# A change to a kernel

A Trainium2 kernel in raw Bass. Each change is traced through the code before it is run; then its result is given, and at the end why.

## The inputs

From the reference program:

~~~python
D_MODEL = 1024
BATCH = 1
SEQ = 512
DEPTH = 1
DEC_BATCH = 8
DEC_SEQ = 1
PAST_LEN = 4096
PAGE_SIZE = 128
PLE_DIM = 256
A_WIDTH = D_MODEL
A_GROUPS = 8
A_GROUP_DIM = A_WIDTH // A_GROUPS
A_CHUNK = 128
GLA_HEADS = 4
GLA_DK = D_MODEL // 2 // GLA_HEADS
GLA_DV = D_MODEL // GLA_HEADS
GLA_RANK = 16
GLA_TAU = 16.0
GLA_CHUNK = 16
PEER_HEADS = 8
PEER_NKEYS = 128
PEER_N = PEER_NKEYS * PEER_NKEYS
PEER_DKEY = 256
PEER_TOPK = 16
PEER_BLOCK = 128
DEEPNORM_ALPHA = (2.0 * DEPTH) ** 0.25
DEEPNORM_BETA = (8.0 * DEPTH) ** -0.25
LN_EPS = 1e-5
IN_SIZES = (A_WIDTH, A_WIDTH, GLA_HEADS * GLA_DK, GLA_HEADS * GLA_DK, GLA_HEADS * GLA_DV, GLA_HEADS * GLA_DV, GLA_RANK, D_MODEL, D_MODEL)
IN_COLS = sum(IN_SIZES)
kernel_name = 'hybrid_gmlp_gla_peer_decoder_step'
_drawn_inputs = setup_inputs
def setup_inputs(seed: int = 0) -> dict:
    key = jax.random.key(seed)
    ks = jax.random.split(key, 32)
    def nrm(k, shape, scale):
        return jax.random.normal(k, shape, jnp.float32) * scale
    return {
        'x_prompt': nrm(ks[0], (BATCH, SEQ, D_MODEL), 1.0),
        'x_sample': nrm(ks[1], (DEC_BATCH, DEC_SEQ, D_MODEL), 1.0),
        'state_gla': nrm(ks[2], (DEPTH, DEC_BATCH, GLA_HEADS, GLA_DK, GLA_DV), 0.5),
        'p_prompt': nrm(ks[3], (DEPTH, BATCH, SEQ, PLE_DIM), 1.0),
        'p_sample': nrm(ks[4], (DEPTH, DEC_BATCH, DEC_SEQ, PLE_DIM), 1.0),
        'w_in': nrm(ks[5], (DEPTH, D_MODEL, IN_COLS), D_MODEL ** -0.5),
        'w_s': nrm(ks[6], (DEPTH, A_GROUPS, A_CHUNK, A_CHUNK), A_CHUNK ** -0.5),
        'b_s': 1.0 + nrm(ks[7], (DEPTH, A_GROUPS, A_CHUNK), 0.1),
        'ln_v_g': 1.0 + nrm(ks[8], (DEPTH, A_WIDTH), 0.05),
        'ln_v_b': nrm(ks[9], (DEPTH, A_WIDTH), 0.02),
        'w_gk': nrm(ks[10], (DEPTH, GLA_RANK, GLA_HEADS * GLA_DK), GLA_RANK ** -0.5),
        'b_gk': nrm(ks[11], (DEPTH, GLA_HEADS * GLA_DK), 0.1),
        'gla_norm_g': 1.0 + nrm(ks[12], (DEPTH, GLA_DV), 0.05),
        'w_br_a': nrm(ks[13], (DEPTH, A_WIDTH, D_MODEL), A_WIDTH ** -0.5),
        'w_br_b': nrm(ks[14], (DEPTH, GLA_HEADS * GLA_DV, D_MODEL), (GLA_HEADS * GLA_DV) ** -0.5),
        'w_o': nrm(ks[15], (DEPTH, D_MODEL, D_MODEL), DEEPNORM_BETA * D_MODEL ** -0.5),
        'ln1_g': 1.0 + nrm(ks[16], (DEPTH, D_MODEL), 0.05),
        'ln1_b': nrm(ks[17], (DEPTH, D_MODEL), 0.02),
        'peer_wq': nrm(ks[18], (DEPTH, D_MODEL, PEER_HEADS * PEER_DKEY), D_MODEL ** -0.5),
        'peer_keys': nrm(ks[19], (DEPTH, PEER_HEADS, 2, PEER_NKEYS, PEER_DKEY // 2), (PEER_DKEY // 2) ** -0.5),
        'peer_u': nrm(ks[20], (DEPTH, PEER_N, D_MODEL), D_MODEL ** -0.5),
        'peer_v': nrm(ks[21], (DEPTH, PEER_N, D_MODEL), DEEPNORM_BETA),
        'ln2_g': 1.0 + nrm(ks[22], (DEPTH, D_MODEL), 0.05),
        'ln2_b': nrm(ks[23], (DEPTH, D_MODEL), 0.02),
        'w_pe': nrm(ks[24], (DEPTH, PLE_DIM, D_MODEL), PLE_DIM ** -0.5),
        'w_pg': nrm(ks[25], (DEPTH, D_MODEL, D_MODEL), D_MODEL ** -0.5),
    }
def setup_inputs(seed=0):
    import zlib
    import numpy as np
    out = dict(_drawn_inputs(seed))
    spreads = {}
    factors = {'ln_v_b': 2.857, 'ln2_b': 3.224}
    for name, (base, spread) in spreads.items():
        noise = np.random.default_rng([zlib.crc32(name.encode()), seed]).standard_normal(out[name].shape)
        drawn = base * np.exp(spread * noise) if base else spread * noise
        out[name] = __import__('jax').numpy.asarray(drawn.astype(out[name].dtype))
    for name, factor in factors.items():
        out[name] = (out[name] * factor).astype(out[name].dtype)
    return out
~~~

## The kernel

This version passes the check below. Parts that the changes do not touch are left out, as marked.

~~~python
import math
from contextlib import ExitStack
import concourse.bass as bass
from concourse import mybir
F32 = mybir.dt.float32
U32 = mybir.dt.uint32
ALU = mybir.AluOpType
ACT = mybir.ActivationFunctionType
AX = mybir.AxisListType
D = 1024
T, S = 512, 8
N = T + S
NT = T // 128
KC = D // 128
G = 8
H, DK, DV, RANK = 4, 128, 256, 16
PH, NK, TOPK = 8, 128, 16
SLOTS = PH * TOPK
EPS = 1e-5
# ... lines 20 to 31 left out
ITERS = NT * PH
UB, VB = 6, 8
LAG = 4
LATE, END = 15, ITERS - 1
FIRST_SUMS = {(1, 3): 0, (1, 6): 4, (1, 10): 8, (1, 15): 12}
FIRST_V = {divmod(k - 3, TOPK): k for k in range(VB)} | {(1, k + 1): k for k in range(VB, 12)} | {(1, k + 2): k for k in (12, 13)} | {
# ... lines 38 to 43 stand in the diff
def group(j):
    return 0 if j < 2 else 1
def rows(j):
    return 128 if j < NT else S
def cols(j):
    return slice(128 * j, 128 * j + rows(j))
# ... lines 50 to 114 left out
def spread_over(events, first, last):
# ... lines 116 to 118 left out
    for e in events:
        at = start + min(int(run / total * n), n - 1)
# ... lines 121 to 123 left out
def turn(g, name, j):
    return [("job", g, name, half, j) for half in range(2)]
# ... lines 126 to 131 left out
def choices_at():
# ... lines 133 to 136 left out
    for r in range(1, ITERS):
        if divmod(r, PH) in DENSE:
# ... lines 139 to 149 left out
        else:
            put(choice(*divmod(r, PH)), r - 3, (0, 2, 6, 10, 13, 14, 16, 18, 20))
    for m, at in enumerate(DENSE):
# ... lines 153 to 158 stand in the diff
    wq = [("job", 0, "wq", i, j) for j in TILES[0] for i in range(PH)]
    first, second = choice(0, 0), choice(0, 1)
    out = mixers(0) + wo[0] + x1[0] + wo[1][:2] + turn(0, "t1", 0) + wq[:1] + first[:2] + wq[1:2] + first[2:4]
# ... lines 162 to 176 left out
    for at, events in takes.items():
        behind[at] = events + behind.get(at, [])
    for j, at in REST_AT.items():
# ... lines 180 to 184 left out
    for part, e in enumerate(x1[1]):
        behind[-1, 6 + 2 * part] = [e] + behind.get((-1, 6 + 2 * part), [])
    choices = choices_at()
    for n in range(-1, ITERS + 2):
        for k in range(TOPK if n <= ITERS else LAG):
# ... lines 190 to 205 left out
            if n in range(ITERS) and k == (0 if n == 1 else 1):
                out.append(("gelu", n))
            if n in range(ITERS) and k == (1 if n == 1 else 3):
                out.append(("weights", n))
# ... lines 210 to 227 stand in the diff
ACT_DONE = {e: n + 1 for n, e in enumerate(e for e in JOB if e[2] not in ON_DVE)}
DVE_DONE = {e: n + 1 for n, e in enumerate(e for e in JOB if e[2] in ON_DVE)}
JOB_AT = list(JOB)
BANKS = 3
FIRST = 32 - S
HELD_BLOCKS = [("wo", i, half) for i in range(2) for half in range(2)] + [("wq", 0, 0), ("wq", 0, 1), ("wq", 1, 0), ("wq", 3, 1)]
HELD_FROM = {("job", 0, "va", i, 1): i for i in range(4)}
HELD_FROM.update({("job", 0, "ua", 3, 1): 4, ("job", 0, "ga", 3, 1): 5, ("job", 0, "z", 1, 1): 6, ("job", 0, "bra", 3, 1): 7})
def stream_of(g):
    names = ("q", "k", "v", "r", "gb", "va", "brb", "ua", "ga", "bra") if g else ("q", "k", "v", "r", "gb", "brb", "va", "ua", "ga", "bra")
    order = [(name, 2 if name in ("q", "k") else 4) for name in names]
# ... lines 239 to 245 left out
def last_job(b):
    return max(n for e, n in JOB.items() if e[1:3] == b[:2] and e[3] // (2 if b[1] in ("wo", "wq") else 1) == b[2])
def numbers(keys):
    return {k: n for n, k in enumerate(keys)}
# ... lines 250 to 256 stand in the diff
    before = k // 2 + 1 if n == SAMPLE_DOTS_AT + 1 else S if n > SAMPLE_DOTS_AT else 0
    return n * TOPK + k + before
def u_sample(b):
    return U_SAMPLE + 3 * b
def v_number(n, k):
    before = 4 * (1 + k // 8) if n == SAMPLE_SUMS_AT - 1 else S if n >= SAMPLE_SUMS_AT else 0
    return n * TOPK + k + before
def v_sample(b):
    return V_SAMPLE + b % 4 + 12 * (b // 4)
def places(first, total, more, until={}):
    free, out, uses, holder = list(range(first)), [], {}, {}
    for m in range(total):
        free = [slot for slot in more.get(m, []) + free if m < until.get(slot, total)]
        slot = free.pop(0)
# ... lines 271 to 276 left out
EARLY = [UB + 2, UB + 3]
U_PLACE = places(UB, u_number(ITERS - 1, TOPK - 1) + 1, {EARLY_FROM: EARLY, U_LATE: [UB, UB + 1]},
                 {slot: EARLY_TO for slot in EARLY})
# ... lines 280 to 287 stand in the diff
    with ExitStack() as ctx:
        def sem(name):
            return ctx.enter_context(nc.semaphore(name))
        def tensor(name, shape, dt=F32):
            return ctx.enter_context(nc.sbuf_tensor(name, shape, dt))
        WORDS = 51944
        base = -(-nc.sbuf_base // 32) * 32
# ... lines 295 to 297 left out
        def at(off, *shape, dtype=F32):
# ... lines 299 to 310 left out
        O_RING = room(RING * 2048)
# ... lines 312 to 315 left out
        x1 = at(O_X1, NT + 1, D)
        O_LNA = room(2 * D)
        lna_g, lna_b = at(O_LNA, D), at(O_LNA + D, D)
        ln2g, ln2b = lna_g, lna_b
# ... lines 320 to 326 left out
        vbuf = [take(D) for _ in range(VB)]
# ... lines 328 to 331 left out
        wpadV = [take(PAIR, 32) for _ in range(2)]
        Q = [take(PH, 256) for _ in range(2)]
# ... lines 334 to 337 left out
        O_X, O_QK, O_R = room(TW), room(TW), room(TW)
# ... lines 339 to 341 left out
        O_L = room(2592)
# ... lines 343 to 350 left out
        mask, ones = take(128), take(128)
        aP = take(128)
        assert place[0] == WORDS, place[0]
        wpg = [at(O_RING, KC, 512), at(O_QK, KC, 512)]
        sg, pT, p_read = at(O_RING + 4096, D), at(O_RING + 5120, 2, 128), at(O_RING + 5376, 2, 128)
        wpe = at(O_X, 2, D)
        x2T = at(O_L, KC, 128)
# ... lines 358 to 362 left out
        vbuf.append(at(O_WS, D))
        ubuf += [at(O_WS + D + D * i, D) for i in range(2)]
        vbuf += ubuf
# ... lines 366 to 371 stand in the diff
            return Q[j % 2][:, h, :] if j < NT else qS[:, h, :]
        ident = tensor("ident", [128, 128])
# ... lines 374 to 387 left out
        bn, mv = ([tensor(f"{n}{i}", [128, *shape]) for i in range(2)] for n, shape in (("bn", (2, 6)), ("mv", (2,))))
        sd, rs = ([tensor(f"{n}{i}", [128, 1]) for i in range(2)] for n in ("sd", "rs"))
# ... lines 390 to 396 left out
        dg, bs0 = tensor("dg", [S, G, S]), tensor("bs0", [1, G, S])
        qpad = tensor("qpad", [128, S, S])
# ... lines 399 to 404 stand in the diff
        blk_in = [sem(f"blk_in{i}") for i in range(RING)]
        held_in = [sem(f"held_in{i}") for i in range(len(HELD))]
        lnv_in, ln1_in, ln2_in, keys_in = (sem(n) for n in ("lnv_in", "ln1_in", "ln2_in", "keys_in"))
        xr_in = [sem(f"xr_in{j}") for j in range(NT + 1)]
        wpg_in, wpe_in, pt_in, pt_ok = sem("wpg_in"), sem("wpe_in"), sem("pt_in"), sem("pt_ok")
        s0_in, s0_out = [sem(f"s0_in{i}") for i in range(2)], [sem(f"s0_out{i}") for i in range(2)]
        const_ok, cst_v, pool_chain, act_chain, dve_chain = (sem(n) for n in (
            "const_ok", "cst_v", "pool_chain", "act_chain", "dve_chain"))
        pj_done, pj_act, pj_dve = sem("pj_done"), sem("pj_act"), sem("pj_dve")
        soft_part, mid_ok, fac_ok, ent_ok, e_ok, qk_ok = (sem(n) for n in (
            "soft_part", "mid_ok", "fac_ok", "ent_ok", "e_ok", "qk_ok"))
        clear_ok = sem("clear_ok")
        att_ok, s_ok, ms_ok, sdo_ok, on_ok, kpad_ok, qpad_ok, s0_new = (sem(n) for n in (
            "att_ok", "s_ok", "ms_ok", "sdo_ok", "on_ok", "kpad_ok", "qpad_ok", "s0_new"))
        var_ok, sd_ok, vn_ok, m_ok, x1_ok, x2_ok = (sem(n) for n in ("var_ok", "sd_ok", "vn_ok", "m_ok", "x1_ok", "x2_ok"))
        varr_ok, sdr_ok, nmr_ok, qn_ok, qt_done, qt_ok, s_done, sc_ok, exp_in, exp_ok, route_ok, idxv_ok = (sem(n) for n in (
            "varr_ok", "sdr_ok", "nmr_ok", "qn_ok", "qt_done", "qt_ok", "s_done", "sc_ok", "exp_in", "exp_ok", "route_ok", "idxv_ok"))
        u_in = [sem(f"u_in{i}") for i in range(len(ubuf))]
        v_in = [sem(f"v_in{i}") for i in range(len(vbuf))]
# ... lines 424 to 432 stand in the diff
                if s >= RING:
                    sp.wait_ge(pj_done, last_job(STREAM[s - RING]) + 1)
# ... lines 435 to 451 left out
            def store_rows():
                for j in range(NT - 1):
                    natural_order = y_all[cols(j), :].rearrange("(j c i) d -> c j i d", j=4, c=4)
# ... lines 455 to 479 left out
            for e in PLAN:
                if e in HELD_FROM:
                    m = HELD_FROM[e]
                    name, i, half = HELD_BLOCKS[m]
# ... lines 484 to 487 left out
                if e[0] == "job":
# ... lines 489 to 527 left out
                    if e[2:4] == ("pe", 3):
                        j = e[4]
                        i = REST[j]
                        if i + 1 < len(rest_order):
                            sp.wait_ge(pt_ok, i + 1)
# ... lines 533 to 546 stand in the diff
                        sp.wait_ge(vn_ok, j + 1)
                        sp.dma_start(cv_p if j == 3 else cv_s, values(j)[0:rows(j)]).then_inc(cv_out, 16)
                    if j == 1:
# ... lines 550 to 553 left out
                        sp.wait_ge(vn_ok, j + 1)
                        load_rows(ln1_g, ln1_b, ln1_in)
            sp.wait_ge(stp_out, 16)
# ... lines 557 to 564 stand in the diff
            pool.memset(ones, 1.0).then_inc(const_ok, 1)
            pool.memset(qpad[:, :, :], 0.0).then_inc(const_ok, 1)
            pool.iota(iotau[:, :], pattern=[[1, TOPK]], base=0, channel_multiplier=0).then_inc(pool_chain, 1)
# ... lines 568 to 573 left out
            def gather_u(m, rows_of):
                slot, _, held_by = U_PLACE[m]
# ... lines 576 to 581 left out
            def gather_v(m, rows_of):
                slot, _, held_by = V_PLACE[m]
# ... lines 584 to 589 left out
            for n in range(-1, ITERS + 2):
# ... lines 591 to 601 left out
                for k in range(TOPK if n <= ITERS else LAG):
# ... lines 603 to 610 left out
                    if (m, i) == (0, 0):
                        pool.wait_ge(pj_done, JOB["job", 0, "wo", 3, 1] + 1)
                    if i == 0:
                        pool.wait_ge(idxv_ok, m // 2 + 1)
# ... lines 615 to 623 stand in the diff
                chain[0] += 1
                ins.then_inc(act_chain, 1)
                act.wait_ge(act_chain, chain[0])
            def evacuate(e):
                _, g, name, i, c = e if len(e) == 5 else (*e, None)
                ng = NG[g]
                src = PJ[:, JOB[e] % BANKS, :]
                act.wait_ge(pj_done, JOB[e] + 1)
                if name == "low":
                    act.activation(gkl[:, 0:ng], src[0:RANK, 0:ng], ACT.Copy).then_inc(pj_act, 1)
                elif name == "decay":
                    act.activation(logT[:, i, 0:ng], src[:, 0:ng], ACT.Identity, bias=bgk[:, i:i + 1]).then_inc(pj_act, 1)
# ... lines 636 to 666 left out
                elif name == "att":
                    act.wait_ge(att_ok, 2 * c + i + 1)
                    act.activation(knat, src[:, 256:512].rearrange("p (a b) -> p a b", a=2), ACT.Copy).then_inc(pj_act, 1)
# ... lines 670 to 672 left out
                elif name == "sk":
                    act.activation(knatS, src[0:S, :].rearrange("p (a b) -> p a b", a=H), ACT.Copy).then_inc(pj_act, 1)
                elif name == "os":
                    head_outputs(NT, i, 1, S, src)
                elif name in ("normv", "norm1", "norm2"):
                    dst = (lna_g, lna_b)[i][:, 512 * c:512 * c + 512]
                    act.activation(dst, src, ACT.Copy).then_inc(pj_act, 1)
                elif name in ("t1", "t2"):
# ... lines 681 to 686 stand in the diff
                    act.activation(sg[0:p, 256 * i:256 * i + 256], src[0:p, 0:256], ACT.Sigmoid).then_inc(pj_act, 1)
            def soft_logs(g):
                act.wait_ge(pj_act, ACT_DONE["job", g, "decay", H - 1])
# ... lines 690 to 717 left out
            def route(j, h, part):
# ... lines 719 to 722 left out
                elif part == 1:
                    act.wait_ge(nmr_ok, r + 1)
                    for i in range(2):
                        half = q[:, 128 * i:128 * i + 128]
# ... lines 727 to 736 left out
            def take_scores(j, h):
# ... lines 738 to 741 left out
                act.activation(scores, R[:, 256:512].rearrange("p (a b) -> p a b", a=2), ACT.Copy).then_inc(sc_ok, 1)
            def spread(m):
                act.wait_ge(w_ok, m + 1)
                if m >= 2:
                    act.wait_ge(v_used, v_number(2 * m - 3, TOPK - 1) + 1)
                act.wait_ge(clear_ok, 2)
                for j in range(4):
                    b = slice(32 * j, 32 * j + 32)
                    dst = wpadV[m % 2].rearrange("p a b -> p (a b)").rearrange("p (c x) -> p c x", c=4)
# ... lines 751 to 756 stand in the diff
                if i:
                    act.wait_ge(pj_done, JOB["job", 1, "pe", 3, list(REST)[i - 1]] + 1)
                if j == NT:
                    act.activation(pT[:, :, 0:p], p_read[:, :, 0:p], ACT.Copy).then_inc(pt_ok, 1)
# ... lines 761 to 764 left out
                last.then_inc(pt_ok, 1)
            act.wait_ge(small_in, 32)
            for e in PLAN:
                what, args = e[0], e[1:]
# ... lines 769 to 780 left out
                elif what in ("vln", "x1", "x2") and args[1] == 0:
                    p, i = rows(args[0]), int(what == "x2")
                    act.wait_ge(var_ok, LN[what, args[0]] + 1)
                    act.activation(sd[i][0:p, :], mv[i][0:p, 1:2], ACT.Sqrt).then_inc(sd_ok, 1)
# ... lines 785 to 790 left out
                elif what == "gelu":
                    n = args[0]
                    act.wait_ge(h_ok, n + 1)
                    act.activation(hact[:, n % 2, :], hraw[:, n % 2, :], ACT.Gelu_apprx_tanh).then_inc(g_ok, 1)
                elif what == "spread":
# ... lines 796 to 811 stand in the diff
                chain[0] += 1
                ins.then_inc(dve_chain, 1)
            def link(ins):
                count(ins)
                v.wait_ge(dve_chain, chain[0])
            v.wait_ge(const_ok, 5)
            v.tensor_scalar(aP.rearrange("p (c j i) -> p c j i", c=4, j=4),
                            ident[:, :].rearrange("p (j c i) -> p c j i", c=4, j=4), ALPHA, None, ALU.mult).then_inc(ap_ok, 1)
            def constants():
                v.wait_ge(ws_in, 16)
                v.wait_ge(row_in, 48)
                v.tensor_tensor(wsT, wsT, mask.unsqueeze(1).broadcast_to([128, G, 128]), ALU.mult).then_inc(cst_v, 1)
# ... lines 824 to 880 left out
            def sample_query(h):
                if h:
                    v.wait_ge(pj_done, JOB["job", 1, "os", h - 1, NT] + 1)
                v.tensor_copy(qpad[:, :, :].rearrange("p a b -> p (a b)")[:, 0:S * S:S + 1],
                              qkT[:, h, 256:CW]).then_inc(qpad_ok, 1)
            def layernorm(what, j, part):
                p, i = rows(j), int(what == "x2")
                t = values(j)[0:p] if what == "vln" else x1[0:p, j, :]
                if part == 0:
                    if what == "vln":
                        v.wait_ge(pj_act, ACT_DONE["job", group(j), "va", 3, j])
                    elif what == "x1":
# ... lines 893 to 903 stand in the diff
                    v.tensor_scalar(mv[i][0:p, 1:2], mv[i][0:p, 1:2], EPS, None, ALU.add).then_inc(var_ok, 1)
                    return
                loaded, n, gain, shift, done = {
# ... lines 907 to 911 left out
                if what == "x2" or group(j):
                    name = {"vln": "normv", "x1": "norm1", "x2": "norm2"}[what]
                    v.wait_ge(pj_act, ACT_DONE["job", 1, name, 1, 1])
                else:
# ... lines 916 to 923 stand in the diff
                    return
                link(v.scalar_tensor_tensor(out=t, in0=t, scalar=mv[i][0:p, 0:1], in1=gain[0:p], op0=ALU.subtract,
# ... lines 926 to 931 stand in the diff
                v.wait_ge(pj_done, JOB[e] + 1)
                if name == "kv":
# ... lines 934 to 936 left out
                    if c:
                        v.tensor_tensor(Sst[:, h0:h0 + 2, :], kv, Sst[:, h0:h0 + 2, :], ALU.add).then_inc(pj_dve, 1)
                        v.wait_ge(pj_dve, n)
# ... lines 940 to 1035 left out
            def route(j, h, part):
# ... lines 1037 to 1076 left out
                else:
# ... lines 1078 to 1085 left out
                    if j < NT and h % 2:
                        pair = (j * PH + h) // 2
# ... lines 1088 to 1091 left out
            def dot(n, k):
# ... lines 1093 to 1096 left out
                slot, before, _ = U_PLACE[m]
# ... lines 1098 to 1104 left out
            def weights(n):
                m, part = n // 2, slice(n % 2 * TOPK, n % 2 * TOPK + TOPK)
# ... lines 1107 to 1112 left out
            for e in PLAN:
                what, args = e[0], e[1:]
# ... lines 1115 to 1131 left out
                elif what == "head":
                    sample_head(*args)
                elif what == "query":
                    sample_query(*args)
# ... lines 1136 to 1147 stand in the diff
                    v.tensor_copy(x1[:, j, :].rearrange("p (a b) -> p a b", a=2), Y[:, :, :]).then_inc(y_read, 1)
                elif what == "route":
                    route(*args)
# ... lines 1151 to 1158 left out
                elif what == "sample dot":
                    for half in range(2):
                        combine(("job", 1, "row", args[0], half))
                elif what == "sample weights":
                    v.wait_ge(gs_ok, 1)
# ... lines 1164 to 1170 stand in the diff
                s = AT[b]
                pe.wait_ge(blk_in[s % RING], 16 * (s // RING + 1))
                return s % RING
# ... lines 1174 to 1176 left out
            def job(e):
                _, g, name, i, c = e if len(e) == 5 else (*e, None)
# ... lines 1179 to 1201 left out
                elif name in ("wo", "wq"):
# ... lines 1203 to 1210 left out
                    for k in range(KC):
# ... lines 1212 to 1216 left out
                        last = mm(out[0:32 if sample_q else p, 0:256], src[:, k, columns_of], w[:, k % 4, i % 2 * 256:i % 2 * 256 + 256],
                                  start=k == 0, stop=k == KC - 1)
                elif name == "pg":
# ... lines 1220 to 1228 stand in the diff
                    pe.wait_ge(pt_ok, REST[c] + 1)
                    for k in range(2):
                        last = mm(out[0:p, 0:256], pT[:, k, 0:p], wpe[:, k, 256 * i:256 * i + 256], start=k == 0, stop=k == 1)
# ... lines 1232 to 1289 left out
                elif name in ("normv", "norm1", "norm2"):
                    arrived, n_in = {"normv": (lnv_in, 64), "norm1": (ln1_in, 64), "norm2": (ln2_in, 32)}[name]
                    pe.wait_ge(arrived, n_in)
                    row = (lna_g, lna_b)[i][0:1, 512 * c:512 * c + 512]
# ... lines 1294 to 1308 left out
                elif name == "ssum":
                    pe.wait_ge(wpad_ok, 1)
                    for b in range(4 * c, 4 * c + 4):
                        m = v_sample(b)
                        slot, before, _ = V_PLACE[m]
# ... lines 1314 to 1316 left out
                else:
                    src = {"bra": uaT, "brb": rT}.get(name, xT)
                    if name == "bra":
                        pe.wait_ge(pj_dve, DVE_DONE["job", g, "z", 1, TILES[g][-1]])
                    elif name == "brb":
                        pe.wait_ge(pj_dve, DVE_DONE["job", g, "ot", 1, TILES[g][-1]])
                    w = ring[block_of(g, name, i)]
                    for k in range(KC):
                        last = mm(out[:, 0:ng], w[:, k, 128 * c:128 * c + 128], src[:, k, 0:ng], start=k == 0,
                                  stop=k == KC - 1)
                last.then_inc(pj_done, 1)
# ... lines 1328 to 1343 stand in the diff
                if r:
                    pe.wait_ge(sc_ok, r)
                for i in range(2):
                    last = nc.tensor.transpose(R[:, i * 128:i * 128 + 128], q[:, 128 * i:128 * i + 128], ident[:, :])
                last.then_inc(qt_done, 1)
            def make_scores(j, h):
# ... lines 1350 to 1352 left out
                for i in range(2):
# ... lines 1354 to 1357 left out
                    for a in range(4):
                        b = slice(32 * a, 32 * a + 32)
                        last = mm(out[b], qT[:, i, b], keysT[:, 2 * (4 * h + a) + i, :], start=True, stop=True)
# ... lines 1361 to 1367 stand in the diff
                    pe.wait_ge(ap_ok, 1)
                    for s in range(2):
                        mm(Y[:, s, :], aP, x1[:, j, 512 * s:512 * s + 512], start=True, stop=False)
                if d % PAIR == 0:
                    pe.wait_ge(wpv_ok, d // PAIR + 1)
                four = [V_PLACE[v_number(n, k + i)][0] for i in range(4)]
                for m in range(v_number(n, k), v_number(n, k) + 4):
                    slot, before, _ = V_PLACE[m]
# ... lines 1376 to 1382 stand in the diff
                        if s == 1:
                            last.then_inc(v_used, 1)
# ... lines 1385 to 1390 stand in the diff
                if what == "job":
                    job(e)
                elif what == "q turn":
                    turn_queries(*args)
# ... lines 1395 to 1409 stand in the diff
    import numpy as np
    import concourse.bacc as bacc
# ... lines 1412 to 1457 left out
    for name, t in ins.items():
        arrays[f"in_{name}"] = np.ascontiguousarray(t)
        aps.append(nc.dram_tensor(f"in_{name}", t.shape, F32, kind="ExternalInput").ap())
    for name, shape in outs.items():
        aps.append(nc.dram_tensor(f"out_{name}", shape, F32, kind="ExternalOutput").ap())
# ... lines 1463 to 1469 left out
~~~

## The check

Each version is built for the chip and then run in the instruction-level simulator with its race detector on. The run must end, and the outputs must be finite and agree with the reference within bounds. A version can fail by a data race, a semaphore race, a deadlock, NaN or inf, wrong values, a read of memory that it has not written, or a refusal by the build. The simulator fills memory that was never written with NaN and refuses most reads of bytes that still belong to an earlier tile.

## Change 1, to the kernel above

~~~diff
--- before.py
+++ after.py
@@ -38,6 +38,8 @@
     (2, k - 14): k for k in (14, 15)}
 X2_OF_FIRST = 2 * PH
 PAIR = 2 * TOPK
+LAST_PAIR = ITERS // 2 - 1
+PARTS, PT, PC = 4, 32, 256
 SAMPLE_ROUTES_AT = 19
 SAMPLE_DOTS_AT, SAMPLE_SUMS_AT = 26, 28
 REST_AT = {0: 18, 1: 20, 2: 27, NT: 30}
@@ -153,6 +155,17 @@
         put(choice(*at), SAMPLE_ROUTES_AT, [11 * m + k for k in (0, 1, 3, 5, 7, 8, 8, 9, 10)])
     put([("samples",)], SAMPLE_ROUTES_AT, (11 * DENSE.index((NT, 1)) + 11,))
     return table
+def finish_part(c):
+    return [("mix", c), ("job", 1, "part turn", c), ("job", 1, "part gate", c), ("gate", c)]
+def closing(c, i):
+    out = [("slot", c, i)]
+    if i == PAIR // PARTS - 1:
+        out.append(("stats", c))
+    if c:
+        at = {0: 0, 2: 1, 3: 2}
+        if i in at:
+            out += finish_part(c - 1)[at[i]:at[i] + (2 if i == 3 else 1)]
+    return out
 def plan():
     x1 = [[("x1", j, part) for part in range(2)] for j in range(NT + 1)]
     wo = [[("job", 0, "wo", i, j) for i in range(4)] for j in TILES[0]]
@@ -210,18 +223,20 @@
                 if n % 2:
                     out.append(("spread", n // 2))
             d = FIRST_SUMS.get((n, k), TOPK * (n - 1) + k - 3 - LAG)
-            if d % 4 == 0 and d in range(ITERS * TOPK) and (d >= TOPK or (n, k) in FIRST_SUMS):
+            if d % 4 == 0 and d in range(LAST_PAIR * PAIR) and (d >= TOPK or (n, k) in FIRST_SUMS):
                 out.append(("sums", *divmod(d, TOPK)))
+                if d + 4 == LAST_PAIR * PAIR:
+                    out += [("base",), ("embed",)]
+            if d % 4 == 0 and d in range(LAST_PAIR * PAIR, ITERS * TOPK):
+                out += [e for i in range(4) for e in closing(*divmod(d % PAIR + i, PAIR // PARTS))]
+            if (n, k) == (END, 12):
+                out += [("masks",), ("compact",)]
             b = (TOPK * (n - SAMPLE_DOTS_AT) + k + 1) // 2
             if k % 2 and b in range(S):
                 out += [("job", 1, "row", b, s) for s in range(2)]
             out += choices.get((n, k), [])
             out += behind.get((n, k), [])
-    out += [("embed",)] + [("x2", NT - 1, part) for part in range(2)]
-    for half, e in enumerate(turn(1, "t2", NT - 1)):
-        out += [e, ("gate start", half)]
-    out += [e for i in range(4) for e in (("job", 1, "pg", i, NT - 1), ("gate", i))]
-    return out
+    return out + finish_part(PARTS - 1)
 PLAN = plan()
 JOB = {e: n for n, e in enumerate(e for e in PLAN if e[0] == "job")}
 ON_DVE = ("kv", "ot", "outer", "brb", "z", "bra", "wo", "pe", "row", "ssum")
@@ -250,7 +265,7 @@
 ROUTE = numbers(e[1:3] for e in PLAN if e[0] == "route" and e[3] == 0)
 LN = numbers(e[:2] for e in PLAN if e[0] in ("vln", "x1", "x2") and e[2] == 0)
 X2 = numbers(e[1] for e in PLAN if e[0] == "x2" and e[2] == 0)
-REST = numbers(e[4] for e in PLAN if e[0] == "job" and e[2:4] == ("pg", 3))
+REST = numbers(e[1] for e in PLAN if e[0] == "order")
 PT_IN = {j: 16 * (REST[j] + 1) for j in REST}
 U_SAMPLE, V_SAMPLE = (SAMPLE_DOTS_AT + 1) * TOPK, (SAMPLE_SUMS_AT - 1) * TOPK
 def u_number(n, k):
@@ -280,8 +295,8 @@
 U_LAST = sorted((m, slot) for slot, m in {p[0]: m for m, p in enumerate(U_PLACE)}.items() if slot not in EARLY)
 V_PLACE = places(VB, v_number(ITERS - 1, TOPK - 1) + 1,
                  {V_LATE: [VB], V_END: [VB + 1 + slot for _, slot in U_LAST]})
-def tokens_of(k):
-    return 8 * (k % 4) + k // 4
+def tokens_of(pair, k):
+    return k if pair == LAST_PAIR else 8 * (k % 4) + k // 4
 def decoder_step(nc, x_all, x_t, state, p_t, w_blk, w_gkl, w_gk, b_gk, ws_t, ws0, b_s, lnv_g, lnv_b, gn_g,
                  w_o, ln1_g, ln1_b, w_q, keys_t, u_tab, v_tab, ln2_g, ln2_b, w_pe, w_pg,
                  y_all, st_p, st_s, cv_p, cv_s):
@@ -366,6 +381,14 @@
         ubuf += [at(O_LNA + D * i, D) for i in range(2)]
         z_bias = Q[1].rearrange("p a b -> p (a b)")[:, 0:G * 128].rearrange("p (a b) -> p a b", a=G)
         hS2 = at(O_L + 1376, 2, S)
+        same_row = mask
+        y_base = Q[0].rearrange("p a b -> p (a b)")[:, 0:D]
+        part_stats, quarter = aP[:, 0:24].rearrange("p (a b) -> p a b", a=PARTS), aP[:, 32:32 + PARTS]
+        x2Tp = x2T.rearrange("p a b -> p (a b)")
+        def piece(c):
+            return slice(PC * c, PC * c + PC)
+        def block(i):
+            return slice(PT * i, PT * i + PT)
         def values(j):
             return x1[:, 2 + j % 2, :] if j < NT else x1[:, NT, :]
         def q_of(j, h):
@@ -399,6 +422,7 @@
         Y = ctx.enter_context(nc.psum_tensor("Y", [128, 2, 512], F32))
         PJ = ctx.enter_context(nc.psum_tensor("PJ", [128, BANKS, 512], F32))
         R = ctx.enter_context(nc.psum_tensor("R", [128, 512], F32))
+        Z = [Y[:, c % 2, 0:PC] for c in range(PARTS)]
         XD = ctx.enter_context(nc.psum_tensor("XD", [128, 1024], F32))
         x_in = [sem(f"x_in{i}") for i in range(KC // 2)]
         x2_in, gl_in, small_in, row_in, ws_in, zb_in = (sem(n) for n in ("x2_in", "gl_in", "small_in", "row_in", "ws_in", "zb_in"))
@@ -424,9 +448,13 @@
         u_used, v_used, h_ok, g_ok, w_ok, wpv_ok, ap_ok, y_done, y_read = (sem(n) for n in (
             "u_used", "v_used", "h_ok", "g_ok", "w_ok", "wpv_ok", "ap_ok", "y_done", "y_read"))
         hs_ok, gs_ok, wpad_ok, ids_ok = (sem(n) for n in ("hs_ok", "gs_ok", "wpad_ok", "ids_ok"))
+        base_ok, masks_ok, compact_ok, z_done, pst_ok, mixed, pvar_ok, psd_ok, px2_ok = (sem(n) for n in (
+            "base_ok", "masks_ok", "compact_ok", "z_done", "pst_ok", "mixed", "pvar_ok", "psd_ok", "px2_ok"))
         x3_ok, em_ok, cv_out, stp_out, y_out = (sem(n) for n in ("x3_ok", "em_ok", "cv_out", "stp_out", "y_out"))
-        block = ctx.enter_context(nc.Block())
-        @block.sync
+        def part_rows(c, i):
+            return y_all[cols(NT - 1), piece(i)].rearrange("(j c i) d -> c j i d", j=4, c=4)[c]
+        program = ctx.enter_context(nc.Block())
+        @program.sync
         def _(sp):
             def load_block(s):
                 b = STREAM[s]
@@ -533,14 +561,12 @@
                             load_p(rest_order[i + 1])
                         sp.wait_ge(x3_ok, 4 * (i + 1))
                         if j == NT:
-                            sp.wait_ge(y_done, NT)
+                            sp.wait_ge(v_used, v_number(ITERS - 1, TOPK - 3) + 1)
                             store_rows()
-                elif e[0] == "gate" and e[1] % 2:
-                    half = slice(512 * (e[1] // 2), 512 * (e[1] // 2) + 512)
+                elif e[0] == "gate":
                     sp.wait_ge(x3_ok, 4 * REST[NT - 1] + e[1] + 1)
-                    natural_order = y_all[cols(NT - 1), half].rearrange("(j c i) d -> c j i d", j=4, c=4)
-                    for c in range(4 if e[1] == 1 else 2):
-                        sp.dma_start(natural_order[c], x1[32 * c:32 * c + 32, NT - 1, half]).then_inc(y_out, 16)
+                    for i in range(4 if e[1] < PARTS - 1 else 2):
+                        sp.dma_start(part_rows(e[1], i), x1[block(i), NT - 1, piece(e[1])]).then_inc(y_out, 16)
                 elif e[0] == "vln" and e[2] == 1:
                     j = e[1]
                     if j >= 3:
@@ -557,8 +583,8 @@
             sp.wait_ge(cv_out, 32)
             for i in range(2):
                 sp.wait_ge(s0_out[i], 16 * (H // 2))
-            sp.wait_ge(y_out, 16 * (4 * NT + 5))
-        @block.gpsimd
+            sp.wait_ge(y_out, 16 * (4 * (NT - 1) + 1 + 4 * PARTS))
+        @program.gpsimd
         def _(pool):
             pool.memset(ident[:, :], 0.0).then_inc(pool_chain, 1)
             pool.memset(mask, 1.0).then_inc(pool_chain, 1)
@@ -615,9 +641,9 @@
                     if m == SAMPLE_SUMS_AT - 1 and i % 8 == 0:
                         for b in range(i // 2, i // 2 + 4):
                             gather_v(v_sample(b), idxT[:, FIRST + b:FIRST + b + 1])
-                    g = tokens_of(m % 2 * TOPK + i)
+                    g = tokens_of(m // 2, m % 2 * TOPK + i)
                     gather_v(v_number(m, i), idxV[m // 2 % 4][:, g:g + 1])
-        @block.scalar
+        @program.scalar
         def _(act):
             chain = [0]
             def link(ins):
@@ -681,6 +707,11 @@
                     p = rows(c)
                     dst = x1T[:, 4 * i:4 * i + 4, local(c)] if name == "t1" else x2T[:, 4 * i:4 * i + 4, 0:p]
                     act.activation(dst, src.rearrange("p (a b) -> p a b", a=4)[:, :, 0:p], ACT.Copy).then_inc(pj_act, 1)
+                elif name == "part turn":
+                    act.activation(x2Tp[:, piece(i)], src[:, 0:PC], ACT.Copy).then_inc(pj_act, 1)
+                elif name == "part gate":
+                    act.wait_ge(x3_ok, 4 * REST[NT - 1])
+                    act.activation(sg[:, piece(i)], src[:, 0:PC], ACT.Sigmoid).then_inc(pj_act, 1)
                 else:
                     p = rows(c)
                     act.wait_ge(x3_ok, 4 * REST[c])
@@ -751,6 +782,17 @@
                     last = act.activation(dst[b, :, 8 * j:8 * j + 33 * 7 + 1:33],
                                           wT[b, m % 2, :].rearrange("p (c i) -> p c i", c=4), ACT.Copy)
                 last.then_inc(wpv_ok, 1)
+            def compact():
+                act.wait_ge(x2_ok, 2 * len(X2))
+                for row in (ln2g, ln2b):
+                    for i in range(1, PARTS):
+                        last = act.activation(row[block(i), piece(0)], row[block(i), piece(i)], ACT.Copy)
+                last.then_inc(compact_ok, 1)
+            def base():
+                act.wait_ge(y_done, NT)
+                for s in range(2):
+                    last = act.activation(y_base[:, 512 * s:512 * s + 512], Y[:, s, :], ACT.Copy)
+                last.then_inc(base_ok, 1)
             def order(j):
                 p, i = rows(j), REST[j]
                 act.wait_ge(pt_in, PT_IN[j])
@@ -796,16 +838,21 @@
                     spread(*args)
                 elif what == "order":
                     order(*args)
-                elif what == "gate" and args[0] == 3:
-                    half = slice(512, 1024)
-                    act.wait_ge(x3_ok, 4 * REST[NT - 1] + 4)
-                    natural_order = y_all[cols(NT - 1), half].rearrange("(j c i) d -> c j i d", j=4, c=4)
-                    for c in range(2, 4):
-                        act.dma_start(natural_order[c], x1[32 * c:32 * c + 32, NT - 1, half]).then_inc(y_out, 16)
+                elif what == "compact":
+                    compact()
+                elif what == "base":
+                    base()
+                elif what == "mix":
+                    act.wait_ge(pvar_ok, args[0] + 1)
+                    act.activation(sd[1][:, :], mv[1][:, 1:2], ACT.Sqrt).then_inc(psd_ok, 1)
+                elif what == "gate" and args[0] == PARTS - 1:
+                    act.wait_ge(x3_ok, 4 * REST[NT - 1] + PARTS)
+                    for i in range(2, 4):
+                        act.dma_start(part_rows(args[0], i), x1[block(i), NT - 1, piece(args[0])]).then_inc(y_out, 16)
                 elif what == "sample dot" and args[0] == S - 1:
                     act.wait_ge(hs_ok, 1)
                     act.activation(aS, hS, ACT.Gelu_apprx_tanh).then_inc(gs_ok, 1)
-        @block.vector
+        @program.vector
         def _(v):
             chain = [0]
             def count(ins):
@@ -893,11 +940,8 @@
                         v.wait_ge(pj_dve, DVE_DONE["job", group(j), "wo", 3, j])
                     elif j == NT:
                         v.wait_ge(pj_dve, DVE_DONE["job", 1, "ssum", 1, 1])
-                    elif j < NT - 1:
+                    else:
                         v.wait_ge(y_read, j + 1)
-                    else:
-                        v.wait_ge(y_done, j + 1)
-                        t = Y[:, :, :].rearrange("p a b -> p (a b)")
                     count(v.bn_stats(bn[i][0:p, 0, :], t[:, 0:512]))
                     link(v.bn_stats(bn[i][0:p, 1, :], t[:, 512:1024]))
                     link(v.bn_aggr(mv[i][0:p, :], bn[i][0:p].rearrange("p a b -> p (a b)")))
@@ -916,8 +960,7 @@
                     v.wait_ge(loaded, n)
                 if what == "x2":
                     for q in (slice(0, 512), slice(512, D)):
-                        src = Y[:, q.start // 512, :] if j == NT - 1 else t[:, q]
-                        link(v.scalar_tensor_tensor(out=t[:, q], in0=src, scalar=mv[i][0:p, 0:1], in1=gain[0:p, q],
+                        link(v.scalar_tensor_tensor(out=t[:, q], in0=t[:, q], scalar=mv[i][0:p, 0:1], in1=gain[0:p, q],
                                                     op0=ALU.subtract, op1=ALU.mult))
                         v.scalar_tensor_tensor(out=t[:, q], in0=t[:, q], scalar=rs[i][0:p, 0:1], in1=shift[0:p, q],
                                                op0=ALU.mult, op1=ALU.add).then_inc(x2_ok, 1)
@@ -926,6 +969,34 @@
                                             op1=ALU.mult))
                 v.scalar_tensor_tensor(out=t, in0=t, scalar=rs[i][0:p, 0:1], in1=shift[0:p], op0=ALU.mult,
                                        op1=ALU.add).then_inc(done, 1)
+            def masks():
+                v.wait_ge(v_used, v_number(ITERS - PH, 0) + 1)
+                rows_of = ident[:, :].rearrange("p (a b) -> p a b", a=PARTS)
+                link(v.tensor_reduce(quarter, rows_of, AX.X, ALU.add))
+                spread_row = same_row.rearrange("p (a b) -> p a b", a=PARTS)
+                first, *others = (rows_of[:, a:a + 1, :].broadcast_to([128, PARTS, PT]) for a in range(PARTS))
+                link(v.tensor_copy(spread_row, first))
+                for other in others:
+                    link(v.tensor_tensor(spread_row, spread_row, other, ALU.add))
+                v.sem_inc(masks_ok, 1)
+            def part_spread(c):
+                v.wait_ge(z_done, c + 1)
+                stats = bn[1][:, 0, :]
+                link(v.bn_stats(stats, Z[c]))
+                v.tensor_tensor(part_stats, stats.unsqueeze(1).broadcast_to([128, PARTS, 6]),
+                                quarter.unsqueeze(2).broadcast_to([128, PARTS, 6]), ALU.mult).then_inc(pst_ok, 1)
+            def part_norm(c):
+                t, gain, shift = x1[:, NT - 1, piece(c)], ln2g[:, piece(0)], ln2b[:, piece(0)]
+                v.wait_ge(mixed, c + 1)
+                link(v.bn_aggr(mv[1][:, :], R[:, 0:6 * PARTS]))
+                v.tensor_scalar(mv[1][:, 1:2], mv[1][:, 1:2], EPS, None, ALU.add).then_inc(pvar_ok, 1)
+                v.wait_ge(compact_ok, 1)
+                link(v.scalar_tensor_tensor(out=t, in0=Z[c], scalar=mv[1][:, 0:1], in1=gain, op0=ALU.subtract,
+                                            op1=ALU.mult))
+                v.wait_ge(psd_ok, c + 1)
+                link(v.reciprocal(rs[1][:, :], sd[1][:, :]))
+                v.scalar_tensor_tensor(out=t, in0=t, scalar=rs[1][:, 0:1], in1=shift, op0=ALU.mult,
+                                       op1=ALU.add).then_inc(px2_ok, 1)
             def combine(e):
                 _, g, name, i, c = e
                 src, n = PJ[:, JOB[e] % BANKS, :], DVE_DONE[e]
@@ -1136,12 +1207,17 @@
                 elif what in ("vln", "x1", "x2"):
                     layernorm(*e)
                 elif what == "gate":
-                    i = args[0]
-                    q = slice(256 * i, 256 * i + 256)
+                    q = piece(args[0])
                     v.wait_ge(em_ok, 1)
-                    v.wait_ge(pj_act, ACT_DONE["job", 1, "pg", i, NT - 1])
+                    v.wait_ge(pj_act, ACT_DONE["job", 1, "part gate", args[0]])
                     link(v.tensor_tensor(sg[:, q], sg[:, q], XD[:, q], ALU.mult))
                     v.tensor_tensor(x1[:, NT - 1, q], x1[:, NT - 1, q], sg[:, q], ALU.add).then_inc(x3_ok, 1)
+                elif what == "masks":
+                    masks()
+                elif what == "stats":
+                    part_spread(*args)
+                elif what == "mix":
+                    part_norm(*args)
                 elif what == "y":
                     j = args[0]
                     v.wait_ge(y_done, j + 1)
@@ -1164,7 +1240,7 @@
                     v.wait_ge(ids_ok, 2)
                     v.tensor_tensor(wpad.rearrange("p a b -> p (a b)")[:, 0:S * S:S + 1], aS, gateT[:, FIRST:32],
                                     ALU.mult).then_inc(wpad_ok, 1)
-        @block.tensor
+        @program.tensor
         def _(pe):
             mm = nc.tensor.matmul
             def block_of(*b):
@@ -1220,9 +1296,21 @@
                     p = rows(c)
                     pe.wait_ge(pj_act, ACT_DONE["job", g, "t2", 1, c])
                     pe.wait_ge(wpg_in, 32)
-                    for k in range(KC // 2 if c == NT - 1 and i < 2 else 0, KC):
+                    for k in range(KC):
                         last = mm(out[0:p, 0:256], x2T[:, k, 0:p], wpg[i // 2][:, k, i % 2 * 256:i % 2 * 256 + 256],
                                   start=k == 0, stop=k == KC - 1)
+                elif name == "part turn":
+                    pe.wait_ge(px2_ok, i + 1)
+                    for a in range(2):
+                        last = nc.tensor.transpose(out[:, a * 128:a * 128 + 128],
+                                                   x1[:, NT - 1, PC * i + 128 * a:PC * i + 128 * a + 128], ident[:, :])
+                elif name == "part gate":
+                    pe.wait_ge(pj_act, ACT_DONE["job", 1, "part turn", i])
+                    for k in range(KC):
+                        chunk = PC * i + 128 * (k % 2) + PT * (k // 2)
+                        for q in range(PARTS):
+                            last = mm(out[block(q), 0:PC], x2Tp[:, chunk:chunk + PT],
+                                      wpg[q // 2][:, k, q % 2 * 256:q % 2 * 256 + 256], start=k == 0, stop=k == KC - 1)
                 elif name == "pe":
                     p = rows(c)
                     pe.wait_ge(wpe_in, 16)
@@ -1328,16 +1416,6 @@
                 if name == "ssum" and i:
                     pe.wait_ge(pj_done, n + 1)
                     pe.sem_inc(v_used, 4)
-            def gate_start(i):
-                n = JOB["job", 1, "pg", i, NT - 1]
-                if JOB_AT[n - BANKS] in ACT_DONE:
-                    pe.wait_ge(pj_act, ACT_DONE[JOB_AT[n - BANKS]])
-                else:
-                    pe.wait_ge(pj_dve, DVE_DONE[JOB_AT[n - BANKS]])
-                pe.wait_ge(pj_act, ACT_DONE["job", 1, "t2", 0, NT - 1])
-                pe.wait_ge(wpg_in, 32)
-                for k in range(KC // 2):
-                    mm(PJ[:, n % BANKS, 0:256], x2T[:, k, :], wpg[0][:, k, 256 * i:256 * i + 256], start=k == 0, stop=False)
             def turn_queries(j, h):
                 r, q = ROUTE[j, h], q_of(j, h)
                 pe.wait_ge(qn_ok, 2 * r + 2)
@@ -1361,7 +1439,7 @@
                 last.then_inc(s_done, 1)
             def sums(n, k):
                 d = n * TOPK + k
-                j, first, final = n // PH, d % SLOTS == 0, d % SLOTS == SLOTS - 4
+                j, first, final = n // PH, d % SLOTS == 0, (d + 4) % SLOTS == 0 or d + 4 == LAST_PAIR * PAIR
                 if first:
                     if j:
                         pe.wait_ge(y_read, j)
@@ -1376,7 +1454,7 @@
                     pe.wait_ge(v_in[slot], 16 * (before + 1))
                 for s in range(2):
                     for i, slot in enumerate(four):
-                        g = tokens_of((d + i) % PAIR)
+                        g = tokens_of(d // PAIR, (d + i) % PAIR)
                         c = g // 8
                         last = mm(Y[32 * c:32 * c + 32, s, :], wpadV[d // PAIR % 2][:, g, :],
                                   vbuf[slot][:, 512 * s:512 * s + 512], start=False, stop=final)
@@ -1385,6 +1463,38 @@
                 if final:
                     pe.wait_ge(v_used, v_number(n, k + 3) + 1)
                     pe.sem_inc(y_done, 1)
+            def base(c):
+                if c < 2:
+                    pe.wait_ge(base_ok, 1)
+                else:
+                    pe.wait_ge(px2_ok, c - 1)
+                for i in range(PARTS):
+                    mm(Z[c][block(i)], ident[:, block(c)], y_base[:, piece(i)], start=True, stop=False)
+            def embed():
+                pe.wait_ge(h_ok, ITERS)
+                pe.wait_ge(pt_ok, REST[NT - 1] + 1)
+                for c in range(PARTS):
+                    for k in range(2):
+                        for i in range(PARTS):
+                            last = mm(XD[block(i), piece(c)], pT[:, k, block(c)], wpe[:, k, piece(i)], start=k == 0,
+                                      stop=k == 1)
+                last.then_inc(em_ok, 1)
+            def part_sum(c, k):
+                g = PAIR // PARTS * c + k
+                m = v_number(ITERS - 2 + g // TOPK, g % TOPK)
+                slot, before, _ = V_PLACE[m]
+                if g == 0:
+                    pe.wait_ge(wpv_ok, LAST_PAIR + 1)
+                if k == 0:
+                    base(c)
+                pe.wait_ge(v_in[slot], 16 * (before + 1))
+                for i in range(PARTS):
+                    last = mm(Z[c][block(i)], wpadV[LAST_PAIR % 2][:, g, :], vbuf[slot][:, piece(i)], start=False,
+                              stop=k == PAIR // PARTS - 1)
+                last.then_inc(v_used, 1)
+                if k == PAIR // PARTS - 1:
+                    pe.wait_ge(v_used, m + 1)
+                    pe.sem_inc(z_done, 1)
             pe.wait_ge(const_ok, 5)
             for e in PLAN:
                 what, args = e[0], e[1:]
@@ -1395,15 +1505,13 @@
                 elif what == "scores":
                     make_scores(*args)
                 elif what == "embed":
-                    pe.wait_ge(h_ok, ITERS)
-                    pe.wait_ge(pt_ok, REST[NT - 1] + 1)
-                    for i in range(2):
-                        for k in range(2):
-                            last = mm(XD[:, 512 * i:512 * i + 512], pT[:, k, :], wpe[:, k, 512 * i:512 * i + 512],
-                                      start=k == 0, stop=k == 1)
-                    last.then_inc(em_ok, 1)
-                elif what == "gate start":
-                    gate_start(*args)
+                    embed()
+                elif what == "slot":
+                    part_sum(*args)
+                elif what == "mix":
+                    pe.wait_ge(masks_ok, 1)
+                    pe.wait_ge(pst_ok, args[0] + 1)
+                    mm(R[:, 0:6 * PARTS], same_row, part_stats, start=True, stop=True).then_inc(mixed, 1)
                 elif what == "sums":
                     sums(*args)
 def kernel(**inputs):
~~~

### Trace

1. The diff, in order.
 - Constants: `LAST_PAIR = 15`, `PARTS, PT, PC = 4, 32, 256`.
 - New plan helpers `finish_part` and `closing`. `plan()` stops `sums` at d = 480, then emits `base`, `embed`, `slot`, `stats`, `mix`, `part turn`, `part gate`, `gate`, plus `masks` and `compact` at `(END, 12)`.
 - `REST` is numbered from `order`; `tokens_of` gains the pair.
 - Aliases: `same_row` on mask, `y_base` on Q[0], `part_stats` and `quarter` on `aP`, `x2Tp` on x2T, and `Z[c]` on Y banks 0 and 1.
 - Nine semaphores; the block is renamed `program`.
 - SP: new store slices and final count. Pool: gather order. ACT: two evacuations, `compact`, `base`, square root, last stores.
 - DVE: the x2 path for tile 3 goes; `masks`, `part_spread`, `part_norm` arrive. PE: `gate_start` goes; `base`, `embed`, `part_sum`, `mix` arrive.

2. Do the weights still match the gathered rows? The last pair gathers column g in order 0..31, and `part_sum` uses `g = 8*c + k` with `m = v_number(30 + g//16, g%16)`. For g = 0, 17, 31 the iterations are 30, 31, 31 with k = 0, 1, 15. Pool uses `m % 2 * TOPK + i`, the same g. Earlier pairs keep the old permutation on both sides. The old sums put g into row block g // 8, so part c owns exactly g = 8c..8c+7.

3. Accumulation in Y. `base(c)` issues four matmuls with `start=True`, each to 32 partitions and 256 columns of one bank. The Trainium skill's PSUM page says such a start clears bits per bank and quadrant. Each block is one quadrant, and the slot matmuls that follow have `start=False`. `ident[:, block(c)]` selects rows 32c..32c+31 of `y_base`, and block i receives columns 256i..256i+255, as the slot matmuls do. Z[2] reuses Z[0], and `base(2)` waits `px2_ok` 1, whose increment sits on the last instruction of `part_norm(0)`. Z[3] waits for 2. No live sum is overwritten.

4. Is Y saved before PE overwrites it? `final` holds at d = 476, the fourth `y_done`; ACT waits for NT = 4, copies both banks, and raises `base_ok`. `base(0)` waits for it. Q[0] held the queries of even tiles, the last being tile 2, so no printed reader remains.

5. Turn and gate. After `part_norm(c)`, partition 32q+r of the piece holds row 32c+r, columns 256q.. onward. The transposes give `x2Tp` chunks; for k = 5 the gate reads `PC*i + 128 + 64`, that is half 1 of block 2, model columns 640..767, matching weight chunk 5. For k = 0 and 7 the columns are 0..127 and 896..1023. The outputs of `part gate` and `embed` use the same block and piece layout, and XD is multiplied in it. SP stores 4, 4, 4 and 2 pieces and ACT the last 2, so 16 stores agree with `4 * PARTS`.

6. Statistics path. `bn_stats` reads Z[c] after `z_done`. `part_stats` should hold six numbers in column group a only when the partition lies in block a. PE sums partitions equal modulo 32 into R, and `bn_aggr` combines four groups. R is free of scores by then, because part 0 needs `wpv_ok` 16, which follows the last routing. The selector is `quarter`. Who writes it before `part_spread(0)` reads it?

7. The only writer is `masks()`: `link(v.tensor_reduce(quarter, rows_of, AX.X, ALU.add))`. Its plan place is `(END, 12)` = (31, 12). The sums index is `TOPK * (n - 1) + k - 3 - LAG`, which is 16(n-1) + k - 7.
 - (31, 7): 480 + 7 - 7 = 480, so slots (0,0)..(0,3).
 - (31, 11): d = 484, so `divmod(4 + i, 8)` gives slots (0,4)..(0,7); at i = 7, `("stats", 0)` is appended.
 - (31, 12): `masks`, `compact`.
 - (31, 15): d = 488, so `slot (1,0)`, `mix 0` and the rest.
 - (33, 3): d = 508, the last slots.
 DVE walks PLAN in order, so `stats 0` runs before `masks`.

8. Does a wait put it right? `part_spread` waits only `z_done`, c + 1. `masks_ok` is waited for by PE alone, in `mix`, after the product has been formed. PE can raise `z_done` 1 without any masks, since `part_sum` waits for `base_ok`, `wpv_ok` and `v_in`. Nothing holds or repeats `stats 0`.

9. What are the bytes? `quarter` is `aP[:, 32:36]`. At the start DVE wrote `aP` as ALPHA times the identity viewed as `(j c i)`. Columns 32..35 are c = 1, j = 0, i = 0..3, nonzero only at partitions 8, 9, 10 and 11, with value about 1.189. So these bytes are written, not virgin memory. PE's last use of aP is before tile 3's sums, so there is no race with PE's reads of it either.

10. The product for part 0 is therefore zero on all partitions but 8..11, and there only one group each survives. Even after `masks` builds a correct `same_row`, the matmul gives R rows with all six fields zero in all four groups, except rows equal to 8..11 modulo 32. The counts are zero too. `bn_aggr` then weighs means by counts whose total is zero, a 0/0. The Trainium skill does not say what aggregation gives for zero counts; a count-weighted form gives NaN. If it gave zeros instead, the mean would be 0 and the variance EPS, and the part would come out finite but wrong.

11. Where does it go? `part_norm(0)` uses `mv[1][:, 0:1]` as the subtrahend, writes x1, and `part turn` and `gate` read that. SP stores it to y rows of part 0. Parts 1 to 3 read `quarter` after `masks` and are sound.

12. Remaining places. `masks` itself waits for the first slot of n = 24, after the last aP matmul. `compact` copies into `piece(0)` from other columns on the same partitions and is waited for by `part_norm`. The lines placing x2 of the sample tile are left out; nothing printed shows a cycle.

13. Weighing. The misordered selector is certain on every schedule, since one in-order engine issues read then write. No race or deadlock is found ahead of it. The stale selector zeroes most counts, so NaN from the aggregation is the likeliest first sign, with finite wrong values as the alternative.

Verdict before the run: it produces NaN or inf (chance of passing: 4 in 100).

### Result

The version produced NaN or inf.

~~~text
NonfiniteError: mv1 has 124 nan elements, 96.875%
~~~

## Trying a fix

Step 7 found the fault: `stats 0` reads `quarter` before `masks` writes it. The 124 NaNs in `mv1` are 96.875% of 128 values, leaving four finite. The repair must plan `masks` ahead of `("stats", 0)` at (31, 11); `compact` can stay.

~~~diff
--- before.py
+++ after.py
@@ -230,6 +230,8 @@
             if d % 4 == 0 and d in range(LAST_PAIR * PAIR, ITERS * TOPK):
                 out += [e for i in range(4) for e in closing(*divmod(d % PAIR + i, PAIR // PARTS))]
+            if (n, k) == (END, 8):
+                out.append(("masks",))
             if (n, k) == (END, 12):
-                out += [("masks",), ("compact",)]
+                out.append(("compact",))
             b = (TOPK * (n - SAMPLE_DOTS_AT) + k + 1) // 2
             if k % 2 and b in range(S):
~~~

At (31, 8) `masks` precedes `stats 0` on DVE, so all four groups get true counts. Its wait is for the first slot of n = 24, which PE plans at (25, 7), so no cycle arises. `compact` keeps its place after the earlier x2 work. No count or space changes. The remaining risk is a fault behind the NaN in the closing parts: the compacted gains, the turned blocks, the last stores, or a left-out reader of `mask`. Chance of passing: 84 in 100.

The patched version passed the check.

The run confirms that placing `masks` before `stats 0` is enough, and that no second fault hid behind the NaN in the simulator; the patched version was not run on a chip. The patch cures the fault and gives up nothing of the change: only the place of `masks` in the plan moves, and `compact` stays. Its wait was already met in plan order at (25, 7), so (31, 9) or (31, 10) would also serve. The worry over a left-out reader of `mask` was a guess.

## Why change 1 failed

The deciding rule is write before read within one engine's order, and it comes from the order of PLAN. A semaphore that only PE waits for cannot put a later write of the vector engine ahead of its earlier read. Before the change there was no selector: tile 3's `bn_stats` waited for `y_done` and fed `bn_aggr` directly on the same engine.

The number of finite rows narrows what step 10 left open. It fits a merge of the groups from 0 onward: rows 8, 40, 72 and 104 meet a count first, while rows of residues 9 to 11 modulo 32 meet 0/0 at the start. That merge is inferred from the count.

The Trainium skill calls the VectorE queue strict FIFO ("PSUM — Partial Sum Buffer"), so a chip would use the wrong selector too; whether its aggregation gives NaN has not been run.

The trace in hindsight. The forecast was right. Step 7 decided it, step 8 showed that `masks_ok` does not protect the vector engine, and step 9 identified the old bytes. Step 10 left open what `bn_aggr` gives for zero counts, and its count-weighted form was a guess that the result bears out; for the simulator, the finite-but-wrong alternative is ruled out. It did not predict the count: 112 rows had no counts at all, and the message fits 12 more, with one nonzero group each, becoming NaN as well. Step 12 rested on left-out lines for the sample tile's x2, and the patched version, which leaves `compact` in its place, passed.

To carry over. When a plan list drives every engine and a setup event is added for a reused buffer, work out its (n, k) place against the first consumer on each engine. On its own engine the setup must stand before the consumer in the plan and be complete before the read, as the `link` calls in `masks` ensure. A wait by the consumer cannot replace that order, since an engine that waits for its own later instruction never reaches it. A consumer on another engine needs a wait that covers the setup.
